# A change to a kernel

A Trainium2 kernel in raw Bass. Each change is traced through the code before it is run; then its result is given, and at the end why.

## The inputs

From the reference program:

~~~python
D_MODEL = 1024
BATCH = 1
SEQ = 256
DEPTH = 2
CONV_WIDTH = D_MODEL // 2
CONV_K = 3
N_HEADS = 8
QK_NOPE_DIM = 64
QK_ROPE_DIM = 32
V_HEAD_DIM = 64
QK_HEAD_DIM = QK_NOPE_DIM + QK_ROPE_DIM
Q_LORA_RANK = 256
KV_LORA_RANK = 128
ROPE_THETA = 10000.0
Q_BLOCK = 128
N_BRANCHES = 2
IN_COLS = 3 * CONV_WIDTH + Q_LORA_RANK + KV_LORA_RANK + QK_ROPE_DIM + N_BRANCHES * D_MODEL
N_EXPERTS = 16
N_GROUPS = 4
EXPERTS_PER_GROUP = N_EXPERTS // N_GROUPS
TOP_K = 2
D_EXPERT = 256
D_SHARED = 256
EPS = 1e-6
kernel_name = "hybrid_conv_mla_grouped_moe_adaln_encoder"
_drawn_inputs = setup_inputs
def setup_inputs(seed: int = 0) -> dict:
    key = jax.random.key(seed)
    ks = jax.random.split(key, 32)
    f32 = jnp.float32
    def nrm(k, shape, fan_in, mult=1.0):
        return jax.random.normal(k, shape, f32) * (mult * fan_in ** -0.5)
    def gain(k, shape):
        return 1.0 + 0.02 * jax.random.normal(k, shape, f32)
    x = jax.random.normal(ks[0], (BATCH, SEQ, D_MODEL), f32)
    c = jax.random.normal(ks[1], (BATCH, D_MODEL), f32)
    offset = jax.random.randint(ks[2], (BATCH, 1), 0, SEQ, dtype=jnp.int32)
    positions = jnp.broadcast_to(jnp.arange(SEQ, dtype=jnp.int32)[None, :], (BATCH, SEQ)) + offset
    L = DEPTH
    return {
        'x': x,
        'c': c,
        'positions': positions,
        'w_ada': nrm(ks[3], (L, D_MODEL, 6 * D_MODEL), D_MODEL, 0.5),
        'b_ada': 0.01 * jax.random.normal(ks[4], (L, 6 * D_MODEL), f32),
        'g_mix': gain(ks[5], (L, D_MODEL)),
        'g_ffn': gain(ks[6], (L, D_MODEL)),
        'w_in': nrm(ks[7], (L, D_MODEL, IN_COLS), D_MODEL),
        'conv_w': nrm(ks[8], (L, CONV_K, CONV_WIDTH), CONV_K),
        'g_q_a': gain(ks[9], (L, Q_LORA_RANK)),
        'w_uq': nrm(ks[10], (L, Q_LORA_RANK, N_HEADS * QK_HEAD_DIM), Q_LORA_RANK),
        'g_kv_a': gain(ks[11], (L, KV_LORA_RANK)),
        'w_ukv': nrm(ks[12], (L, KV_LORA_RANK, N_HEADS * (QK_NOPE_DIM + V_HEAD_DIM)), KV_LORA_RANK),
        'g_qn': gain(ks[13], (L, QK_HEAD_DIM)),
        'g_kn': gain(ks[14], (L, QK_HEAD_DIM)),
        'w_conv_out': nrm(ks[15], (L, CONV_WIDTH, D_MODEL), CONV_WIDTH),
        'w_attn_out': nrm(ks[16], (L, N_HEADS * V_HEAD_DIM, D_MODEL), N_HEADS * V_HEAD_DIM),
        'w_o': nrm(ks[17], (L, D_MODEL, D_MODEL), D_MODEL),
        'w_router': nrm(ks[18], (D_MODEL, N_EXPERTS), D_MODEL),
        'b_router': 0.01 * jax.random.normal(ks[19], (N_EXPERTS,), f32),
        'w_e_gate': nrm(ks[20], (L, N_EXPERTS, D_MODEL, D_EXPERT), D_MODEL),
        'w_e_up': nrm(ks[21], (L, N_EXPERTS, D_MODEL, D_EXPERT), D_MODEL),
        'w_e_down': nrm(ks[22], (L, N_EXPERTS, D_EXPERT, D_MODEL), D_EXPERT),
        'w_s_gate': nrm(ks[23], (L, D_MODEL, D_SHARED), D_MODEL),
        'w_s_up': nrm(ks[24], (L, D_MODEL, D_SHARED), D_MODEL),
        'w_s_down': nrm(ks[25], (L, D_SHARED, D_MODEL), D_SHARED),
    }
def setup_inputs(seed=0):
    import zlib
    import numpy as np
    out = dict(_drawn_inputs(seed))
    spreads = {}
    factors = {'g_q_a': 8.0, 'g_kv_a': 5.121, 'g_qn': 8.0, 'g_kn': 8.0}
    for name, (base, spread) in spreads.items():
        noise = np.random.default_rng([zlib.crc32(name.encode()), seed]).standard_normal(out[name].shape)
        drawn = base * np.exp(spread * noise) if base else spread * noise
        out[name] = __import__('jax').numpy.asarray(drawn.astype(out[name].dtype))
    for name, factor in factors.items():
        out[name] = (out[name] * factor).astype(out[name].dtype)
    return out
~~~

## The kernel

This version passes the check below. Parts that the changes do not touch are left out, as marked.

~~~python
from contextlib import ExitStack
import numpy as np
import concourse.bass as bass
from concourse import mybir
from concourse.alu_op_type import AluOpType as ALU
ACT = mybir.ActivationFunctionType
AX = mybir.AxisListType
F32 = mybir.dt.float32
BF16 = mybir.dt.bfloat16
I32 = mybir.dt.int32
F32R = mybir.dt.float32r
P = 128
EPS = 1e-6
ROPE_THETA = 10000.0
BANK = 512
SLOTS = 64
HIGH_BITS = -4096
CHUNK = 4096
RING = 5
class Signal:
    def __init__(self, sem, per_layer=1):
        self.sem, self.per_layer = sem, per_layer
    def __call__(self, layer, n=1):
        return self.sem, layer * self.per_layer + n
def trunk(nc, x, c, positions, w_ada, b_ada, g_mix, g_ffn, w_in, conv_w, g_q_a, w_uq, g_kv_a, w_ukv,
          g_qn, g_kn, w_conv_out, w_attn_out, w_o, w_router, b_router, w_e_gate, w_e_up, w_e_down,
          w_s_gate, w_s_up, w_s_down, out):
    _, S, D = x.shape
    L = w_in.shape[0]
    CW = w_conv_out.shape[1]
    QR, KR = w_uq.shape[1], w_ukv.shape[1]
    E, F = w_e_gate.shape[1], w_e_gate.shape[3]
    DH = g_qn.shape[1]
    NH = w_uq.shape[2] // DH
    VD = w_attn_out.shape[1] // NH
    ND = w_ukv.shape[2] // NH - VD
    RD = DH - ND
    HALF = RD // 2
    GRP = 4
    EPG = E // GRP
    T = S // P
    C = D // P
    NB = CW // P
    LAT = QR + KR + RD
    QB = QR // P
    PAIRS = E // 2
    GROUPS = S // SLOTS
    EXTRAS = 8
    assert 2 * S // SLOTS <= EXTRAS
    ITERS = EXTRAS // 2
    SCALE = DH ** -0.5
    FC = F // P
    UNITS = 22
    F_LOADED = 6 * 16
# ... lines 55 to 59 left out
    with ExitStack() as ctx:
        def sb(name, shape, dt=F32):
            return ctx.enter_context(nc.sbuf_tensor(name, shape, dt))
        def signal(name, per_layer=1):
            return Signal(ctx.enter_context(nc.semaphore(name)), per_layer)
# ... lines 65 to 73 left out
        ada_bias = sb("ada_bias", [P, 2, BANK])
        mod_cols = sb("mod_cols", [P, 2, 3, 2 * C])
        gain = sb("gain", [P, 2, 2, C])
        ident = sb("ident", [P, P])
        tri = sb("tri", [P, P], BF16)
        ones = sb("ones", [P, P], BF16)
        slot_id = sb("slot_id", [P, SLOTS])
        count_up = sb("count_up", [P, E + 1])
        lower = sb("lower", [P, GRP, EPG])
        b_router_sb = sb("b_router_sb", [P, E])
        head_gain = sb("head_gain", [P, L, 2, DH])
        NPRM = 2 * C + QB + 1 + 3 * NB
        cols = sb("cols", [P, L * NPRM])
        c_act = sb("c_act", [P, C, 32])
# ... lines 88 to 115 left out
        def over(name, start, shape):
            nc.sbuf_base = start
            t = nc.alloc_sbuf_tensor(name, shape, F32R)
            nc.sbuf_base = work_end
            return t
        def work_address(a):
            return work_end - 4 * (17928 - a)
        def part(a, *shape):
            n = int(np.prod(shape))
            names = "abcd"[:len(shape)]
            v = work[:, a:a + n]
            if len(shape) == 1:
                return v
            return v.rearrange(f"p ({' '.join(names)}) -> p {' '.join(names)}",
                               **{k: s for k, s in zip(names, shape)})
        xn = part(0, T, D)
        merged = part(0, C, S)
        cc_tmp = part(2048, 2, BANK)
        u = part(3072, NB, S + 2)
        yc = part(4104, NB, S)
        qk = part(5128, T, 2, NH, DH)
        sq = part(8200, 2 * NH, DH)
        lat_n = part(8200, T, QR + KR)
        v_sb = part(9736, T, NH, VD)
        qkT = part(10760, 2, 2, S)
        tanh_b = part(11784, C, S)
        oT = part(13832, NH // 2, S)
        probs = part(14856, 2, T, S)
        rot_tmp = part(14856, 4, 2 * NH, HALF)
        probsT = part(15880, 2, T, S)
# ... lines 146 to 168 left out
        NF = E * (GROUPS - 1)
        LEAD = 32
# ... lines 171 to 180 left out
        psum = ctx.enter_context(nc.psum_tensor("psum", [P, 8, BANK], F32))
# ... lines 182 to 190 left out
        consts = signal("consts_ready")
# ... lines 192 to 194 left out
        c_tanh = signal("c_tanh_ready")
        c_ready = signal("c_act_ready")
        angles_ready = signal("angles_ready")
        rope_ready = signal("cos_sin_ready")
        dve = signal("vector_step_done")
        pool = signal("pool_step_done")
        ada_sums = signal("ada_sums")
        ada_row_ready = signal("ada_row_ready")
        ada_turned = signal("ada_turned")
        mod_ready = signal("mod_columns_ready")
        gate_ready = signal("gate_row_ready", 2)
        gain_ready = signal("gain_ready", 2)
        x_squares = signal("x_squares_ready", 2)
# ... lines 208 to 222 left out
        unit_psum = signal("unit_in_psum", UNITS)
# ... lines 224 to 296 left out
        chunks, number = [], {}
        def chunk(key, pieces, freed_by):
            number[key] = len(chunks)
            chunks.append((pieces, freed_by))
        def ada_chunks(s, parts=range(4)):
            w = w_ada[s // 3, :, (s % 3) * 4 * BANK:(s % 3 + 1) * 4 * BANK].rearrange("(c p) n -> p c n", p=P)
            for i in parts:
                chunk(("ada", s, i), [(2, 0, 0, w[:, 2 * i:2 * i + 2, :])], ada_sums(0, 4 * s + i + 1))
        def in_chunk(l, key, a, n, freed_by):
            chunk((key, l), [(C, 0, 0, w_in[l, :, a:a + n].rearrange("(c p) n -> p c n", p=P))], freed_by)
        ada_chunks(0)
        for l in range(L):
            in_chunk(l, "lat", o_lat, LAT, lat_psum(l, T))
            in_chunk(l, "cc", o_cc, CW, unit_psum(l, 3))
# ... lines 311 to 340 left out
            for k in range(3):
                chunk(("extra", l, k), [], moe_psum(l))
        def slot(key, k):
            return ring[:, number[key] % RING, :].rearrange("p (k n) -> p k n", k=k)
        def loaded(key):
            n = number[key]
            return slot_loaded[n % RING].sem, 16 * len(pieces_before(n))
        def pieces_before(n):
            return [q for i in range(n % RING, n + 1, RING) for q in chunks[i][0]]
        PRM = {}
# ... lines 351 to 355 left out
        NROWS = at
        def col(name, l, i, n=1):
            return cols[:, PRM[name, l] + i:PRM[name, l] + i + n]
# ... lines 359 to 362 left out
        def _(sp):
            sp.wait_ge(c_loaded.sem, 16)
            def load_pair(l, j):
                slots = [ring[:, number["extra", l, k] % RING, :] for k in range(3)]
                for k in range(2):
                    e = sp.value_load(extra_expert[0:1, bass.ds(2 * j + k, 1)], min_val=0, max_val=E - 1)
                    dst = slots[k].rearrange("p (c n) -> p c n", c=C)
                    for at, w in ((0, w_e_gate), (F, w_e_up)):
                        sp.dma_start(dst[:, :, at:at + F], w[l, bass.ds(e, 1)].rearrange("e (c p) n -> p (e c) n", p=P)) \
                            .then_inc(x_loaded_w.sem, 16)
                    dst = slots[2].rearrange("p (k n) -> p k n", k=2 * FC)
                    sp.dma_start(dst[:, k * FC:(k + 1) * FC, :],
                                 w_e_down[l, bass.ds(e, 1)].rearrange("e (c p) n -> p (e c) n", p=P)) \
                        .then_inc(x_loaded_w.sem, 16)
            def load_first_extras(l):
                for k in range(3):
                    sp.wait_ge(*chunks[number["extra", l, k] - RING][1])
                sp.wait_ge(*extras_ready(l))
                listed = sp.value_load(n_extras[0:1, 0:1], min_val=0, max_val=EXTRAS)
                with sp.If(listed > 0):
                    load_pair(l, 0)
                return listed
            def load_further_extras(l, listed):
                before = sp.value_load(passes_before[0:1, 0:1], min_val=0, max_val=L * ITERS)
                with sp.Fori(1, ITERS) as j:
                    with sp.If(listed > 2 * j):
                        sp.wait_ge(x_free.sem, j + before + 1)
                        load_pair(l, j)
            for n, (pieces, _) in enumerate(chunks):
                for l in range(L):
                    if n == number["extra", l, 0]:
                        listed = load_first_extras(l)
                    if n == number["extra", l, 2] + RING - 2:
                        load_further_extras(l, listed)
                if n >= RING and pieces:
                    sp.wait_ge(*chunks[n - RING][1])
                for rows, a, at, src in pieces:
                    width = src.shape[2]
                    dst = ring[:, n % RING, :].rearrange("p (k n) -> p k n", k=rows)[:, a:a + src.shape[1], at:at + width]
                    sp.dma_start(dst, src).then_inc(slot_loaded[n % RING].sem, 16)
                if n == 0:
                    sp.dma_start(x_sb[:, :, :], x[0].rearrange("(t p) d -> p t d", p=P)).then_inc(x_loaded.sem, 16)
                if n == 1:
                    sp.wait_ge(params_loaded.sem, 16 * (9 + T))
                for l in range(L):
                    if n == number["cc", l]:
                        if l:
                            sp.wait_ge(*up_psum(l - 1, 2 * T))
                        sp.dma_start(uq_sb, w_uq[l].rearrange("(c p) n -> p c n", p=P)).then_inc(latw_loaded.sem, 16)
                        sp.dma_start(ukv_sb, w_ukv[l]).then_inc(latw_loaded.sem, 16)
                    if n == number["shared", l]:
                        if l:
                            sp.wait_ge(*s_down_psum(l - 1))
                        sp.dma_start(sdown_sb[:, :, :], w_s_down[l].rearrange("(c p) n -> p c n", p=P)) \
                            .then_inc(sdown_loaded.sem, 16)
            load_further_extras(L - 1, listed)
            sp.wait_ge(*moe_added(L - 1))
            sp.dma_start(out[0].rearrange("(t p) d -> p t d", p=P), x_sb[:, :, :]).then_inc(out_stored.sem, 16)
            sp.wait_ge(out_stored.sem, 16)
        @block.gpsimd
        def _(gp):
            step = [0]
            def link(ins):
                step[0] += 1
                ins.then_inc(pool.sem, 1)
                gp.wait_ge(pool.sem, step[0])
            link(gp.memset(ident[:, :], 0.0))
            gp.affine_select(out=ident[:, :], in_=ident[:, :], compare_op=ALU.not_equal, fill=1.0, base=0,
                             pattern=[[-1, P]], channel_multiplier=1).then_inc(consts.sem, 1)
            link(gp.memset(tri[:, :], 1.0))
            gp.affine_select(out=tri[:, :], in_=tri[:, :], compare_op=ALU.is_gt, fill=0.0, base=0,
                             pattern=[[1, P]], channel_multiplier=-1).then_inc(consts.sem, 1)
            gp.memset(ones[:, :], 1.0).then_inc(consts.sem, 1)
            gp.iota(ids_i, pattern=[[1, SLOTS]], base=-2 * S, channel_multiplier=0).then_inc(consts.sem, 1)
            gp.iota(count_i, pattern=[[1, E + 1]], base=0, channel_multiplier=0).then_inc(consts.sem, 1)
            gp.memset(minus_half[:, :], -0.5).then_inc(consts.sem, 1)
            gp.wait_ge(*consts(0, 6))
            def power(l, n, width):
                gp.wait_ge(*ms_ready(l, n))
                gp.tensor_tensor(rstd[:, 0:width], mean_sq[:, 0:width], minus_half[:, 0:width], ALU.pow) \
                    .then_inc(rstd_ready.sem, 1)
                gp.wait_ge(*rstd_ready(l, n))
            def gates(l, which):
                gp.wait_ge(*ada_row_ready(0, 3 * l + 2 + which))
                if l:
                    gp.wait_ge(*(mix_added if which == 0 else moe_added)(l - 1))
                first = 0 if which == 0 else 2
                for j in range(2):
                    q = 32 * (first + j)
                    ins = gp.partition_broadcast(gate_rows[:, which, j * BANK:(j + 1) * BANK], ada_row[q:q + 1, :], P)
                    if j == 0:
                        link(ins)
                ins.then_inc(gate_ready.sem, 1)
                gp.wait_ge(*gate_ready(l, which + 1))
            for l in range(L):
                power(l, 1, T)
                power(l, 2, 2 * T)
                power(l, 3, 2 * NH)
                power(l, 4, 2 * NH)
                gates(l, 0)
                gates(l, 1)
                power(l, 5, T)
        @block.scalar
        def _(act):
            def load_bias(s):
                if s >= 2:
                    act.wait_ge(*ada_row_ready(0, s - 1))
                for j in range(4):
                    a = ((s % 3) * 4 + j) * BANK
                    act.dma_start(ada_bias[32 * j:32 * j + 32, s % 2, :],
                                  b_ada[s // 3, a:a + BANK].partition_broadcast(32)) \
                        .then_inc(bias_loaded[s % 2].sem, 16)
# ... lines 475 to 494 left out
            def mod_columns(s, bank):
                act.wait_ge(*ada_turned(0, s + 1))
                src = psum[:, bank, :].rearrange("p (b j r) -> p j b r", b=4, r=32)[:, :, :, 0]
                nc.scalar.activation(mod_cols[:, (s // 3) % 2, s % 3, :].rearrange("p (j b) -> p j b", b=4), src,
                                     ACT.Identity).then_inc(mod_ready.sem, 1)
                if s + 2 < 3 * L:
                    load_bias(s + 2)
            def square_x(l, which):
                if which:
                    act.wait_ge(*mix_added(l))
                elif l:
                    act.wait_ge(*moe_added(l - 1))
                else:
                    act.wait_ge(x_loaded.sem, 16)
                for t in range(T):
                    ins = nc.scalar.activation(xn[:, t, :], x_sb[:, t, :], ACT.Square, accum_out=sumsq[:, t, 0:1])
                ins.then_inc(x_squares.sem, 1)
            def modulate_half(l, which):
                act.wait_ge(*gain_ready(l, which + 1))
                for b in range(2):
                    act.wait_ge(*xnT_ready(l, 4 * which + b + 1))
                    for k in range(2):
                        q = 2 * b + k
                        ins = nc.scalar.activation(hT[:, q, :], psum[:, 3 + b, k * S:(k + 1) * S], ACT.Identity,
                                                   bias=sh_of(l, which)[:, q:q + 1],
                                                   scale=gain[:, l % 2, which, q:q + 1])
                ins.then_inc(hT_act.sem, 1)
# ... lines 522 to 526 left out
            for l in range(L):
# ... lines 528 to 536 left out
                def copy_cc(j):
                    act.wait_ge(*unit_psum(l, 2 * j + 1))
                    nc.scalar.activation(cc_tmp[:, j, :], psum[:, 0, :], ACT.Identity).then_inc(cc_ready.sem, 1)
# ... lines 540 to 560 left out
                def square_qk(t):
                    act.wait_ge(*qkv_copied(l, 2 * t + 2))
                    act.wait_ge(*lat_ready(l, t + 1))
                    if t:
                        act.wait_ge(*ms_ready(l, 3))
                    nc.scalar.activation(sq[:, :, :], qk[:, t].rearrange("p a h d -> p (a h) d"), ACT.Square) \
                        .then_inc(qk_squares.sem, 1)
                def copy_ya(j):
                    act.wait_ge(*unit_psum(l, 7 + j))
                    nc.scalar.activation(merged[:, 2 * j:2 * j + 2, :].rearrange("p c s -> p (c s)"),
                                         psum[:, j % 2, :], ACT.Identity, scale=0.5).then_inc(ya_ready.sem, 1)
                def tanh_unit(n):
                    act.wait_ge(*unit_psum(l, n + 1))
                    if n < 14:
                        j = n - 10
                        if j >= 2:
                            act.wait_ge(*ga_used(l, j - 1))
                        nc.scalar.activation(tanh_a[:, j % 2, :], psum[:, n % 2, :], ACT.Tanh, scale=0.5) \
                            .then_inc(ga_tanh.sem, 1)
                    else:
                        j = n - 14
                        nc.scalar.activation(tanh_b[:, 2 * j:2 * j + 2, :].rearrange("p c s -> p (c s)"),
                                             psum[:, n % 2, :], ACT.Tanh, scale=0.5).then_inc(gb_tanh.sem, 1)
# ... lines 584 to 590 left out
                def copy_qkT(h):
                    act.wait_ge(*qkT_psum(l, h + 1))
                    if h >= 2:
                        act.wait_ge(*scores_psum(l, h - 1))
                    nc.scalar.activation(qkT[0:DH, h % 2].rearrange("p a s -> p (a s)"), psum[0:DH, 2, :],
                                         ACT.Identity).then_inc(qkT_ready.sem, 1)
                copy_qkT(0)
                for h in range(NH):
# ... lines 599 to 604 left out
                        ins = nc.scalar.activation(probs[:, h % 2, t, :], psum[:, 4 + h % 2, t * S:(t + 1) * S], ACT.Exp,
                                                   bias=bias_m[:, h % 2, t:t + 1], scale=SCALE,
                                                   accum_out=denom[:, h % 2, t:t + 1])
                    ins.then_inc(exp_done.sem, 1)
                    if h < 7:
                        tanh_unit(11 + h)
                    if h == 4:
                        mod_columns(3 * l + 1, 3)
                    act.wait_ge(*pT_psum(l, h + 1))
                    if h >= 2:
                        act.wait_ge(*pv_psum(l, h - 1))
                    nc.scalar.activation(probsT[:, h % 2].rearrange("p a s -> p (a s)"), psum[:, 6, :],
                                         ACT.Identity).then_inc(pT_ready.sem, 1)
                mod_columns(3 * l + 2, 3)
                square_x(l, 1)
                modulate_half(l, 1)
                if l + 1 < L:
                    mod_columns(3 * l + 3, 7)
                act.wait_ge(*router_psum(l))
                nc.scalar.activation(router_out[0:E, :], psum[0:E, 5, 0:S], ACT.Identity).then_inc(router_copied.sem, 1)
# ... lines 625 to 643 left out
                def copy_y(i):
                    act.wait_ge(*down_psum(l, 2 * i + 1))
                    nc.scalar.activation(y[:, 0:BANK], psum[:, 7, :], ACT.Identity).then_inc(y_act.sem, 1)
# ... lines 647 to 679 left out
        def _(ve):
            step = [0]
            def link(ins):
                step[0] += 1
                ins.then_inc(dve.sem, 1)
                ve.wait_ge(dve.sem, step[0])
            for i in range(HALF):
                nc.vector.memset(freq[:, i:i + 1], float(np.float32(ROPE_THETA ** (-i / HALF))))
            nc.vector.memset(passes_f[:, :], 0.0)
            link(nc.vector.memset(lower[:, :, :], 0.0))
            for i in range(1, GRP):
                ins = nc.vector.memset(lower[:, i, 0:i], 1.0)
            link(ins)
            ve.wait_ge(*consts(0, 6))
            nc.vector.tensor_copy(slot_id[:, :], ids_i)
            link(nc.vector.tensor_copy(count_up[:, :], count_i))
            ve.wait_ge(*c_tanh(0))
            link(nc.vector.scalar_tensor_tensor(out=c_tmp[:, 1, :], in0=c_tmp[:, 0, :], scalar=1.0,
                                                in1=psum[:, 5, 0:C], op0=ALU.add, op1=ALU.mult))
            nc.vector.tensor_scalar(c_act[:, :, :], c_tmp[:, 1, :].unsqueeze(2).broadcast_to([P, C, 32]), 0.5, None,
# ... lines 700 to 722 left out
            def mean_squares(l, n, outs):
                for k, (dst, src, width) in enumerate(outs):
                    ins = nc.vector.tensor_scalar(dst, src, 1.0 / width, EPS, ALU.mult, ALU.add)
                ins.then_inc(ms_ready.sem, 1)
                ve.wait_ge(*rstd_ready(l, n))
            def norm_x(l, which):
                ve.wait_ge(*x_squares(l, which + 1))
                mean_squares(l, 5 if which else 1, [(mean_sq[:, 0:T], sumsq[:, :, 0], D)])
                for t in range(T):
                    ins = nc.vector.tensor_scalar(xn[:, t, :], x_sb[:, t, :], rstd[:, t:t + 1], None, ALU.mult)
                ins.then_inc(xn_ready.sem, 1)
            def add_bias(s, bank):
                ve.wait_ge(*ada_sums(0, 4 * s + 4))
                ve.wait_ge(bias_loaded[s % 2].sem, 64 * (s // 2 + 1))
                if s:
                    ve.wait_ge(*ada_turned(0, s))
                    if s % 3 == 0:
                        ve.wait_ge(*gate_ready(s // 3 - 1, 2))
                    elif s % 3 == 2:
                        ve.wait_ge(*gate_ready(s // 3, 1))
                nc.vector.tensor_tensor(ada_row[:, :], psum[:, bank, :], ada_bias[:, s % 2, :], ALU.add) \
                    .then_inc(ada_row_ready.sem, 1)
            def gains(s):
                l, k = divmod(s, 3)
                ve.wait_ge(*mod_ready(0, s + 1))
                which = 0 if k == 0 else 1
                nc.vector.scalar_tensor_tensor(out=gain[:, l % 2, which, :], in0=sc_of(l, which), scalar=1.0,
                                               in1=col("g_ffn" if which else "g_mix", l, 0, C),
                                               op0=ALU.add, op1=ALU.mult).then_inc(gain_ready.sem, 1)
                ve.wait_ge(*gain_ready(l, which + 1))
            def modulate_half(l, which):
                for b in range(2, 4):
                    ve.wait_ge(*xnT_ready(l, 4 * which + b + 1))
                    for k in range(2):
                        q = 2 * b + k
                        ins = nc.vector.tensor_scalar(hT[:, q, :], psum[:, 3 + b, k * S:(k + 1) * S],
                                                      gain[:, l % 2, which, q:q + 1], sh_of(l, which)[:, q:q + 1],
                                                      ALU.mult, ALU.add)
                ins.then_inc(hT_dve.sem, 1)
# ... lines 762 to 767 left out
            for l in range(L):
# ... lines 769 to 782 left out
                for j in range(2):
                    ve.wait_ge(*cc_ready(l, j + 1))
                    ve.wait_ge(*unit_psum(l, 2 * j + 2))
                    nc.vector.tensor_tensor(u[:, 2 * j:2 * j + 2, 1:S + 1],
                                            psum[:, 1, :].rearrange("p (c s) -> p c s", c=2),
# ... lines 788 to 799 left out
                for j in range(2):
                    ve.wait_ge(*unit_psum(l, 5 + j))
                    nc.vector.tensor_tensor(yc[:, 2 * j:2 * j + 2, :], psum[:, j, :].rearrange("p (c s) -> p c s", c=2),
                                            yc[:, 2 * j:2 * j + 2, :], ALU.mult).then_inc(conv_ready.sem, 1)
# ... lines 804 to 825 left out
                def gate_a(j):
                    ve.wait_ge(*ga_tanh(l, j + 1))
                    ve.wait_ge(*ya_ready(l, j + 1))
                    m = merged[:, 2 * j:2 * j + 2, :].rearrange("p c s -> p (c s)")
                    nc.vector.scalar_tensor_tensor(out=m, in0=tanh_a[:, j % 2, :], scalar=1.0, in1=m,
                                                   op0=ALU.add, op1=ALU.mult).then_inc(ga_used.sem, 1)
                def copy_oT(j):
                    ve.wait_ge(*pv_psum(l, 2 * j + 2))
                    nc.vector.tensor_copy(oT[:, j, :], psum[:, 7, 0:S]).then_inc(oT_ready.sem, 1)
                gate_a(0)
                for h in range(NH):
                    ve.wait_ge(*scores_psum(l, h + 1))
                    link(nc.vector.tensor_reduce(top[:, h % 2, :], psum[:, 4 + h % 2, :].rearrange("p (t s) -> p t s", t=T),
                                                 AX.X, ALU.max))
                    nc.vector.tensor_scalar(bias_m[:, h % 2, :], top[:, h % 2, :], -SCALE, None, ALU.mult) \
                        .then_inc(bias_ready.sem, 1)
                    ve.wait_ge(*exp_done(l, h + 1))
                    link(nc.vector.reciprocal(denom[:, h % 2, :], denom[:, h % 2, :]))
                    for t in range(T):
                        ins = nc.vector.tensor_scalar(probs[:, h % 2, t, :], probs[:, h % 2, t, :],
                                                      denom[:, h % 2, t:t + 1], None, ALU.mult)
                    ins.then_inc(probs_ready.sem, 1)
                    if h < 3:
                        gate_a(1 + h)
                    if h == 3:
                        add_bias(3 * l + 1, 3)
                    if h >= 2 and h % 2 == 0:
                        copy_oT(h // 2 - 1)
                add_bias(3 * l + 2, 3)
                copy_oT(NH // 2 - 1)
                gains(3 * l + 2)
                for j in range(4):
                    ve.wait_ge(*unit_psum(l, 19 + j))
                    ve.wait_ge(*gb_tanh(l, j + 1))
                    nc.vector.scalar_tensor_tensor(out=cc_tmp[:, j % 2, :],
                                                   in0=tanh_b[:, 2 * j:2 * j + 2, :].rearrange("p c s -> p (c s)"),
                                                   scalar=1.0, in1=psum[:, j % 2, :], op0=ALU.add, op1=ALU.mult) \
                        .then_inc(yb_gated.sem, 1)
                    ve.wait_ge(*yb_gated(l, j + 1))
                    m = merged[:, 2 * j:2 * j + 2, :].rearrange("p c s -> p (c s)")
                    nc.vector.scalar_tensor_tensor(out=m, in0=cc_tmp[:, j % 2, :], scalar=0.5, in1=m,
                                                   op0=ALU.mult, op1=ALU.add).then_inc(merged_ready.sem, 1)
                def add_gated(which, sig, order, done):
                    ve.wait_ge(*gate_ready(l, which + 1))
                    for n, (t, half) in enumerate(order):
                        if sig is mix_psum:
                            ve.wait_ge(*sig(l, n + 1))
                        tmp = cc_tmp[:, n % 2, :]
                        xs = x_sb[:, t, half * BANK:(half + 1) * BANK]
                        link(nc.vector.tensor_tensor(tmp, psum[:, 2 * t + half, :],
                                                     gate_rows[:, which, half * BANK:(half + 1) * BANK], ALU.mult))
                        ins = nc.vector.tensor_tensor(xs, xs, tmp, ALU.add)
                    ins.then_inc(done.sem, 1)
                add_gated(0, mix_psum, [(t, h) for h in range(2) for t in range(T)], mix_added)
                norm_x(l, 1)
                if l + 1 < L:
                    add_bias(3 * l + 3, 7)
                modulate_half(l, 1)
                if l + 1 < L:
                    gains(3 * l + 3)
                nc.vector.tensor_scalar(x_masked.bitcast(I32), xn.bitcast(I32), HIGH_BITS, None, ALU.bitwise_and) \
                    .then_inc(masked_ready.sem, 1)
# ... lines 888 to 890 left out
                R = lambda k: r_small[:, k, :]
# ... lines 892 to 896 left out
                def first_ranks(values, groups, n, rank):
                    full = [P, groups, n, n]
                    v = values.rearrange("p (g i) -> p g i", i=n)
                    vi, vj = v.unsqueeze(3).broadcast_to(full), v.unsqueeze(2).broadcast_to(full)
                    low = lower[:, :, :].unsqueeze(1).broadcast_to(full)
                    a, b, d = (pairwise[:, k, 0:groups] for k in range(3))
                    nc.vector.tensor_tensor(a, vj, vi, ALU.is_gt)
                    link(nc.vector.tensor_tensor(b, vj, vi, ALU.is_equal))
                    link(nc.vector.tensor_tensor(d, b, low, ALU.mult))
                    link(nc.vector.tensor_tensor(b, a, d, ALU.add))
                    link(nc.vector.tensor_reduce(rank.rearrange("p (g i) -> p g i", i=n), b, AX.X, ALU.add))
# ... lines 908 to 1050 left out
                ve.wait_ge(*moe_psum(l))
                add_gated(1, moe_psum, [(t, h) for t in range(T) for h in range(2)], moe_added)
        @block.tensor
        def _(pe):
            def turn(dst, src):
                return nc.tensor.transpose(dst, src, ident[0:src.shape[0], 0:src.shape[0]])
            def ada_products(s, bank, parts=range(4)):
                for i in parts:
                    pe.wait_ge(*loaded(("ada", s, i)))
                    w = slot(("ada", s, i), 2)
                    for k in range(2):
                        q = 2 * i + k
                        for j in range(4):
                            ins = nc.tensor.matmul(psum[32 * j:32 * j + 32, bank, :], c_act[:, q, :],
                                                   w[:, k, j * BANK:(j + 1) * BANK], start=q == 0, stop=q == C - 1)
                    ins.then_inc(ada_sums.sem, 1)
            def ada_turn(s, bank):
                pe.wait_ge(*ada_row_ready(0, s + 1))
                for b in range(4):
                    ins = turn(psum[:, bank, b * P:(b + 1) * P], ada_row[:, b * P:(b + 1) * P])
                ins.then_inc(ada_turned.sem, 1)
            def turn_x(l, which):
                pe.wait_ge(*xn_ready(l, which + 1))
                for b in range(4):
                    for k in range(2):
                        for t in range(T):
                            q = 2 * b + k
                            ins = turn(psum[:, 3 + b, k * S + t * P:k * S + (t + 1) * P], xn[:, t, q * P:(q + 1) * P])
                    ins.then_inc(xnT_ready.sem, 1)
            def unit(l, n, w, src, k, a):
                b = n % 2
                if n >= 2:
                    pe.wait_ge(*bank_emptied(l, n))
                for m in range(2):
                    for q in range(k):
                        ins = nc.tensor.matmul(psum[:, b, m * S:(m + 1) * S], w[:, q, a + m * P:a + (m + 1) * P],
                                               src[:, q, :], start=q == 0, stop=q == k - 1)
                ins.then_inc(unit_psum.sem, 1)
            def bank_emptied(l, n):
                p = n - 2
# ... lines 1091 to 1097 left out
                    return ya_ready(l, p - 5)
                if p < 14:
                    return ga_tanh(l, p - 9)
                if p < 18:
                    return gb_tanh(l, p - 13)
                return yb_gated(l, p - 17)
            pe.wait_ge(*consts(0, 6))
            pe.wait_ge(c_loaded.sem, 16)
            turn(psum[:, 5, 0:C], c_rows).then_inc(c_psum.sem, 1)
            pe.wait_ge(*c_ready(0))
            ada_products(0, 7)
            pe.wait_ge(params_loaded.sem, 16 * (9 + T))
            turn(psum[:, 6, 0:NROWS], rows[0:NROWS, :]).then_inc(cols_psum.sem, 1)
            ada_turn(0, 7)
            for l in range(L):
                turn_x(l, 0)
                pe.wait_ge(*hT_act(l, 1))
                pe.wait_ge(*hT_dve(l, 1))
                pe.wait_ge(*loaded(("lat", l)))
                w = slot(("lat", l), C)
                for t in range(T):
# ... lines 1119 to 1122 left out
                def conv_unit(n, key, a):
                    pe.wait_ge(*loaded((key, l)))
                    unit(l, n, slot((key, l), C), hT, C, a)
                conv_unit(0, "cc", 0)
# ... lines 1127 to 1133 left out
                conv_unit(3, "cx", S)
                def up_q(t, bank):
                    for a, n in ((0, BANK), (BANK, NH * DH - BANK)):
                        for q in range(QB):
                            ins = nc.tensor.matmul(psum[:, bank + a // BANK, 0:n], latT[:, q, t * P:(t + 1) * P],
                                                   uq_sb[:, q, a:a + n], start=q == 0, stop=q == QB - 1)
                    ins.then_inc(up_psum.sem, 1)
                def up_kv(t, bank):
                    for a in range(2):
                        ins = nc.tensor.matmul(psum[:, bank + a, :], latT[:, QB, t * P:(t + 1) * P],
                                               ukv_sb[:, a * BANK:(a + 1) * BANK], start=True, stop=True)
                    ins.then_inc(up_psum.sem, 1)
# ... lines 1146 to 1158 left out
                def gate_unit(n):
                    key = ("ga%d" if n < 14 else "gb%d") % ((n - 10) % 4 // 2)
                    pe.wait_ge(*loaded((key, l)))
                    unit(l, n, slot((key, l), C), hT, C, (n % 2) * S)
                def turn_qk(h):
                    if h:
                        pe.wait_ge(*qkT_ready(l, h))
                    for a in range(2):
                        for t in range(T):
                            ins = turn(psum[0:DH, 2, a * S + t * P:a * S + (t + 1) * P], qk[:, t, a, h, :])
                    ins.then_inc(qkT_psum.sem, 1)
                def turn_probs(h):
                    pe.wait_ge(*probs_ready(l, h + 1))
                    if h:
                        pe.wait_ge(*pT_ready(l, h))
                    for k in range(T):
                        for t in range(T):
                            ins = turn(psum[:, 6, k * S + t * P:k * S + (t + 1) * P],
                                       probs[:, h % 2, t, k * P:(k + 1) * P])
                    ins.then_inc(pT_psum.sem, 1)
                def apply_probs(h):
                    pe.wait_ge(*pT_ready(l, h + 1))
                    if h >= 2 and h % 2 == 0:
                        pe.wait_ge(*oT_ready(l, h // 2))
                    a = (h % 2) * VD
                    for k in range(T):
                        ins = nc.tensor.matmul(psum[a:a + VD, 7, 0:S], v_sb[:, k, h, :], probsT[:, h % 2, k, :],
                                               start=k == 0, stop=k == T - 1)
                    ins.then_inc(pv_psum.sem, 1)
# ... lines 1188 to 1191 left out
                for h in range(NH):
# ... lines 1193 to 1198 left out
                        ins = nc.tensor.matmul(psum[:, 4 + h % 2, t * S:(t + 1) * S],
                                               qkT[0:DH, h % 2, 0, t * P:(t + 1) * P], qkT[0:DH, h % 2, 1, :],
                                               start=True, stop=True)
                    ins.then_inc(scores_psum.sem, 1)
                    if h < 7:
                        gate_unit(11 + h)
                    if h < 4:
                        ada_products(3 * l + 1, 3, [h])
                    elif h == 4:
                        ada_turn(3 * l + 1, 3)
                    else:
                        if h == 5:
                            pe.wait_ge(*mod_ready(0, 3 * l + 2))
                        ada_products(3 * l + 2, 3, [h - 5] if h < 7 else [2, 3])
                    turn_probs(h)
                    if h:
                        apply_probs(h - 1)
                ada_turn(3 * l + 2, 3)
                apply_probs(NH - 1)
                pe.wait_ge(*oT_ready(l, NH // 2))
                pe.wait_ge(*loaded(("attn", l)))
                for j in range(4):
                    unit(l, 18 + j, slot(("attn", l), NB), oT, NB, j * S)
                pe.wait_ge(*merged_ready(l, 4))
                pe.wait_ge(*mod_ready(0, 3 * l + 3))
                for half in range(2):
                    pe.wait_ge(*loaded((f"wo{half}", l)))
                    w = slot((f"wo{half}", l), C)
                    for t in range(T):
                        for q in range(C):
                            ins = nc.tensor.matmul(psum[:, 2 * t + half, :], merged[:, q, t * P:(t + 1) * P], w[:, q, :],
                                                   start=q == 0, stop=q == C - 1)
                        ins.then_inc(mix_psum.sem, 1)
                if l + 1 < L:
                    ada_products(3 * l + 3, 7)
                turn_x(l, 1)
                if l + 1 < L:
                    ada_turn(3 * l + 3, 7)
                pe.wait_ge(*hT_act(l, 2))
                pe.wait_ge(*hT_dve(l, 2))
                for q in range(C):
                    ins = nc.tensor.matmul(psum[0:E, 5, 0:S], router_sb[:, q, :], hT[:, q, :], start=q == 0,
                                           stop=q == C - 1)
                ins.then_inc(router_psum.sem, 1)
                pe.wait_ge(*loaded(("shared", l)))
                w = slot(("shared", l), C)
                def shared_block(m, bank, sig=None):
                    for q in range(C):
                        ins = nc.tensor.matmul(psum[:, bank, (m % FC) * S:(m % FC + 1) * S], w[:, q, m * P:(m + 1) * P],
                                               hT[:, q, :], start=q == 0, stop=q == C - 1)
                    if sig:
                        ins.then_inc(sig.sem, 1)
# ... lines 1251 to 1258 left out
                if l + 1 < L:
                    pe.wait_ge(*mod_ready(0, 3 * l + 4))
                nc.tensor.matmul(psum[:, 7, 0:E], tri[:, :], sel_b[:, 0, :], start=True, stop=True)
                nc.tensor.matmul(psum[:, 7, E:2 * E], ones[:, :], sel_b[:, 0, :], start=True, stop=False)
# ... lines 1263 to 1317 left out
                def turn_act(i):
                    pe.wait_ge(*act_ready(l, i + 1))
                    if i:
                        pe.wait_ge(*y_dve(l, i))
                    for q in range(FC):
                        ins = turn(psum[:, 6, q * P:(q + 1) * P], e_act[:, i % 2, q * P:(q + 1) * P])
                    ins.then_inc(aT_psum.sem, 1)
# ... lines 1325 to 1338 left out
                def add_tokens(i):
                    pe.wait_ge(*y_act(l, i + 1))
                    pe.wait_ge(*y_dve(l, i + 1))
                    for t in range(T):
                        for half in range(2):
                            ins = nc.tensor.matmul(psum[:, 2 * t + half, :], combT[:, i, t * P:(t + 1) * P],
                                                   y[:, half * BANK:(half + 1) * BANK], start=False,
                                                   stop=i == PAIRS - 1)
                    ins.then_inc(added_psum.sem, 1)
# ... lines 1348 to 1410 left out
_INS = ["x", "c", "positions", "w_ada", "b_ada", "g_mix", "g_ffn", "w_in", "conv_w", "g_q_a", "w_uq", "g_kv_a",
        "w_ukv", "g_qn", "g_kn", "w_conv_out", "w_attn_out", "w_o", "w_router", "b_router", "w_e_gate", "w_e_up",
        "w_e_down", "w_s_gate", "w_s_up", "w_s_down"]
def kernel(**inputs):
# ... lines 1415 to 1418 left out
    for name in _INS:
        a = np.ascontiguousarray(inputs[name])
        arrays[f"in_{name}"] = a
        args.append(nc.dram_tensor(f"in_{name}", a.shape, mybir.dt.from_np(a.dtype), kind="ExternalInput").ap())
    shape = arrays["in_x"].shape
    args.append(nc.dram_tensor("out_0", shape, F32, kind="ExternalOutput").ap())
# ... lines 1425 to 1428 left out
~~~

## The check

Each version is built for the chip and then run in the instruction-level simulator with its race detector on. The run must end, and the outputs must be finite and agree with the reference within bounds. A version can fail by a data race, a semaphore race, a deadlock, NaN or inf, wrong values, a read of memory that it has not written, or a refusal by the build. The simulator fills memory that was never written with NaN and refuses most reads of bytes that still belong to an earlier tile.

## Change 1, to the kernel above

~~~diff
--- before.py
+++ after.py
@@ -77,6 +77,7 @@
         ident = sb("ident", [P, P])
         tri = sb("tri", [P, P], BF16)
         ones = sb("ones", [P, P], BF16)
+        ones_f = sb("ones_f", [P, 32])
         slot_id = sb("slot_id", [P, SLOTS])
         count_up = sb("count_up", [P, E + 1])
         lower = sb("lower", [P, GRP, EPG])
@@ -136,6 +137,7 @@
         qk = part(5128, T, 2, NH, DH)
         sq = part(8200, 2 * NH, DH)
         lat_n = part(8200, T, QR + KR)
+        ada_acc = part(3072, 4 * BANK)
         v_sb = part(9736, T, NH, VD)
         qkT = part(10760, 2, 2, S)
         tanh_b = part(11784, C, S)
@@ -198,7 +200,9 @@
         rope_ready = signal("cos_sin_ready")
         dve = signal("vector_step_done")
         pool = signal("pool_step_done")
-        ada_sums = signal("ada_sums")
+        ada_products_done = signal("ada_products_done", 4)
+        ada_scaled = signal("ada_rows_scaled", 8)
+        ada_in_psum = signal("ada_in_psum", 2)
         ada_row_ready = signal("ada_row_ready")
         ada_turned = signal("ada_turned")
         mod_ready = signal("mod_columns_ready")
@@ -301,7 +305,8 @@
         def ada_chunks(s, parts=range(4)):
             w = w_ada[s // 3, :, (s % 3) * 4 * BANK:(s % 3 + 1) * 4 * BANK].rearrange("(c p) n -> p c n", p=P)
             for i in parts:
-                chunk(("ada", s, i), [(2, 0, 0, w[:, 2 * i:2 * i + 2, :])], ada_sums(0, 4 * s + i + 1))
+                chunk(("ada", s, i), [(2, 0, 0, w[:, 2 * i:2 * i + 2, :])],
+                      ada_scaled(s // 3, 4 * (s % 3) - 3 + i) if s % 3 else ada_products_done(s // 3, i + 1))
         def in_chunk(l, key, a, n, freed_by):
             chunk((key, l), [(C, 0, 0, w_in[l, :, a:a + n].rearrange("(c p) n -> p c n", p=P))], freed_by)
         ada_chunks(0)
@@ -433,10 +438,11 @@
             gp.affine_select(out=tri[:, :], in_=tri[:, :], compare_op=ALU.is_gt, fill=0.0, base=0,
                              pattern=[[1, P]], channel_multiplier=-1).then_inc(consts.sem, 1)
             gp.memset(ones[:, :], 1.0).then_inc(consts.sem, 1)
+            gp.memset(ones_f[:, :], 1.0).then_inc(consts.sem, 1)
             gp.iota(ids_i, pattern=[[1, SLOTS]], base=-2 * S, channel_multiplier=0).then_inc(consts.sem, 1)
             gp.iota(count_i, pattern=[[1, E + 1]], base=0, channel_multiplier=0).then_inc(consts.sem, 1)
             gp.memset(minus_half[:, :], -0.5).then_inc(consts.sem, 1)
-            gp.wait_ge(*consts(0, 6))
+            gp.wait_ge(*consts(0, 7))
             def power(l, n, width):
                 gp.wait_ge(*ms_ready(l, n))
                 gp.tensor_tensor(rstd[:, 0:width], mean_sq[:, 0:width], minus_half[:, 0:width], ALU.pow) \
@@ -608,14 +614,14 @@
                     ins.then_inc(exp_done.sem, 1)
                     if h < 7:
                         tanh_unit(11 + h)
-                    if h == 4:
+                    if h == 5:
                         mod_columns(3 * l + 1, 3)
                     act.wait_ge(*pT_psum(l, h + 1))
                     if h >= 2:
                         act.wait_ge(*pv_psum(l, h - 1))
                     nc.scalar.activation(probsT[:, h % 2].rearrange("p a s -> p (a s)"), psum[:, 6, :],
                                          ACT.Identity).then_inc(pT_ready.sem, 1)
-                mod_columns(3 * l + 2, 3)
+                mod_columns(3 * l + 2, 4)
                 square_x(l, 1)
                 modulate_half(l, 1)
                 if l + 1 < L:
@@ -690,7 +696,7 @@
             for i in range(1, GRP):
                 ins = nc.vector.memset(lower[:, i, 0:i], 1.0)
             link(ins)
-            ve.wait_ge(*consts(0, 6))
+            ve.wait_ge(*consts(0, 7))
             nc.vector.tensor_copy(slot_id[:, :], ids_i)
             link(nc.vector.tensor_copy(count_up[:, :], count_i))
             ve.wait_ge(*c_tanh(0))
@@ -732,7 +738,7 @@
                     ins = nc.vector.tensor_scalar(xn[:, t, :], x_sb[:, t, :], rstd[:, t:t + 1], None, ALU.mult)
                 ins.then_inc(xn_ready.sem, 1)
             def add_bias(s, bank):
-                ve.wait_ge(*ada_sums(0, 4 * s + 4))
+                ve.wait_ge(*(ada_in_psum(s // 3, s % 3) if s % 3 else ada_products_done(s // 3, 4)))
                 ve.wait_ge(bias_loaded[s % 2].sem, 64 * (s // 2 + 1))
                 if s:
                     ve.wait_ge(*ada_turned(0, s))
@@ -832,6 +838,21 @@
                 def copy_oT(j):
                     ve.wait_ge(*pv_psum(l, 2 * j + 2))
                     nc.vector.tensor_copy(oT[:, j, :], psum[:, 7, 0:S]).then_inc(oT_ready.sem, 1)
+                def scale_rows(s, i, parts=range(2)):
+                    ve.wait_ge(*loaded(("ada", s, i)))
+                    w = slot(("ada", s, i), 2)
+                    for k in parts:
+                        q = 2 * i + k
+                        if q == 0:
+                            ins = nc.vector.tensor_scalar(ada_acc, w[:, 0, :], c_act[:, 0, 0:1], None, ALU.mult)
+                        else:
+                            ins = nc.vector.scalar_tensor_tensor(out=ada_acc, in0=w[:, k, :], scalar=c_act[:, q, 0:1],
+                                                                 in1=ada_acc, op0=ALU.mult, op1=ALU.add)
+                        if k == 0:
+                            link(ins)
+                        else:
+                            ins.then_inc(ada_scaled.sem, 1)
+                            ve.wait_ge(*ada_scaled(s // 3, 4 * (s % 3) - 3 + i))
                 gate_a(0)
                 for h in range(NH):
                     ve.wait_ge(*scores_psum(l, h + 1))
@@ -847,13 +868,17 @@
                     ins.then_inc(probs_ready.sem, 1)
                     if h < 3:
                         gate_a(1 + h)
-                    if h == 3:
-                        add_bias(3 * l + 1, 3)
+                    if h < 4:
+                        if h == 0:
+                            ve.wait_ge(*unit_psum(l, 10))
+                        scale_rows(3 * l + 1, h)
+                    elif h < 7:
+                        if h == 4:
+                            add_bias(3 * l + 1, 3)
+                        scale_rows(3 * l + 2, h - 4)
                     if h >= 2 and h % 2 == 0:
                         copy_oT(h // 2 - 1)
-                add_bias(3 * l + 2, 3)
                 copy_oT(NH // 2 - 1)
-                gains(3 * l + 2)
                 for j in range(4):
                     ve.wait_ge(*unit_psum(l, 19 + j))
                     ve.wait_ge(*gb_tanh(l, j + 1))
@@ -865,6 +890,10 @@
                     m = merged[:, 2 * j:2 * j + 2, :].rearrange("p c s -> p (c s)")
                     nc.vector.scalar_tensor_tensor(out=m, in0=cc_tmp[:, j % 2, :], scalar=0.5, in1=m,
                                                    op0=ALU.mult, op1=ALU.add).then_inc(merged_ready.sem, 1)
+                    if j < 2:
+                        scale_rows(3 * l + 2, 3, [j])
+                add_bias(3 * l + 2, 4)
+                gains(3 * l + 2)
                 def add_gated(which, sig, order, done):
                     ve.wait_ge(*gate_ready(l, which + 1))
                     for n, (t, half) in enumerate(order):
@@ -1054,8 +1083,8 @@
         def _(pe):
             def turn(dst, src):
                 return nc.tensor.transpose(dst, src, ident[0:src.shape[0], 0:src.shape[0]])
-            def ada_products(s, bank, parts=range(4)):
-                for i in parts:
+            def ada_products(s, bank):
+                for i in range(4):
                     pe.wait_ge(*loaded(("ada", s, i)))
                     w = slot(("ada", s, i), 2)
                     for k in range(2):
@@ -1063,7 +1092,13 @@
                         for j in range(4):
                             ins = nc.tensor.matmul(psum[32 * j:32 * j + 32, bank, :], c_act[:, q, :],
                                                    w[:, k, j * BANK:(j + 1) * BANK], start=q == 0, stop=q == C - 1)
-                    ins.then_inc(ada_sums.sem, 1)
+                    ins.then_inc(ada_products_done.sem, 1)
+            def ada_reduce(s, bank):
+                pe.wait_ge(*ada_scaled(s // 3, 4 * (s % 3)))
+                for j in range(4):
+                    ins = nc.tensor.matmul(psum[32 * j:32 * j + 32, bank, :], ones_f[:, :],
+                                           ada_acc[:, j * BANK:(j + 1) * BANK], start=True, stop=True)
+                ins.then_inc(ada_in_psum.sem, 1)
             def ada_turn(s, bank):
                 pe.wait_ge(*ada_row_ready(0, s + 1))
                 for b in range(4):
@@ -1101,7 +1136,7 @@
                 if p < 18:
                     return gb_tanh(l, p - 13)
                 return yb_gated(l, p - 17)
-            pe.wait_ge(*consts(0, 6))
+            pe.wait_ge(*consts(0, 7))
             pe.wait_ge(c_loaded.sem, 16)
             turn(psum[:, 5, 0:C], c_rows).then_inc(c_psum.sem, 1)
             pe.wait_ge(*c_ready(0))
@@ -1202,26 +1237,24 @@
                     ins.then_inc(scores_psum.sem, 1)
                     if h < 7:
                         gate_unit(11 + h)
-                    if h < 4:
-                        ada_products(3 * l + 1, 3, [h])
-                    elif h == 4:
+                    if h == 4:
+                        ada_reduce(3 * l + 1, 3)
+                    elif h == 5:
                         ada_turn(3 * l + 1, 3)
-                    else:
-                        if h == 5:
-                            pe.wait_ge(*mod_ready(0, 3 * l + 2))
-                        ada_products(3 * l + 2, 3, [h - 5] if h < 7 else [2, 3])
                     turn_probs(h)
                     if h:
                         apply_probs(h - 1)
-                ada_turn(3 * l + 2, 3)
                 apply_probs(NH - 1)
                 pe.wait_ge(*oT_ready(l, NH // 2))
                 pe.wait_ge(*loaded(("attn", l)))
                 for j in range(4):
                     unit(l, 18 + j, slot(("attn", l), NB), oT, NB, j * S)
+                ada_reduce(3 * l + 2, 4)
                 pe.wait_ge(*merged_ready(l, 4))
                 pe.wait_ge(*mod_ready(0, 3 * l + 3))
                 for half in range(2):
+                    if half:
+                        ada_turn(3 * l + 2, 4)
                     pe.wait_ge(*loaded((f"wo{half}", l)))
                     w = slot((f"wo{half}", l), C)
                     for t in range(T):
~~~

### Trace

1. The hunks, in order.
- New SBUF tensor `ones_f` [128, 32] fp32.
- `ada_acc = part(3072, 4 * BANK)`: work elements 3072 to 5119, over `cc_tmp`'s end boundary, `u` (3072 to 4103) and `yc` (4104 to 5127).
- `ada_sums` is replaced by `ada_products_done` (4 a layer), `ada_scaled` (8), `ada_in_psum` (2).
- `freed_by` of the ada chunks moves to the new signals.
- GpSimd memsets `ones_f`; `consts` waits go from 6 to 7 on gp, ve, pe.
- ScalarE: `mod_columns(3l+1, 3)` moves to h = 5; `mod_columns(3l+2, ...)` reads bank 4.
- `add_bias` waits on `ada_in_psum` or `ada_products_done`.
- VectorE: new `scale_rows` writes `ada_acc`; `add_bias(3l+1, 3)` moves to h = 4; `add_bias(3l+2, 4)` and `gains(3l+2)` move behind the j loop.
- TensorE: new `ada_reduce` reads `ada_acc`, writes bank 3 or 4; `ada_turn(3l+1, 3)` moves to h = 5; `ada_turn(3l+2, 4)` moves into the `wo` loop at `half` = 1; the h == 5 wait on `mod_ready(0, 3l+2)` goes.

2. Constants. The increments of `consts` are ident, tri, ones, ones_f, two iotas and minus_half: 7, matching the three waits. `ones_f` is written before TensorE passes `consts(0, 7)`.

3. Signal counts. For s = 1, i = 0..3, `4 * (s % 3) - 3 + i` gives 1..4; for s = 2 it gives 5..8; layer 1 adds 8. `scale_rows` increments `ada_scaled` once per chunk, at k = 1. The split call `scale_rows(3l+2, 3, [j])` links at j = 0 and increments to 8 at j = 1. `ada_reduce` waits for 4 and 8. `ada_in_psum(0, 1)` = 1, `(0, 2)` = 2, layer 1 gives 3 and 4. `ada_products_done(1, 4)` = 8 after s = 0 and s = 3. All counts are consistent.

4. Operands. `c_act[:, q, 0:1]` is a [128, 1] pointer scalar; all SBUF inputs start at partition 0. The reduce computes ones_f.T @ ada_acc: [128, 32] against [128, 512], output 32 partitions at 32j, 512 fp32 columns, one bank. The sum over partitions of c[p, q]·w[p, q, n], accumulated over q, equals the old product. Each j has `start=True` in its own quadrant, so the groups are independent. The declarations of `work` and `ring` are left out, so their dtypes are not judged.

5. Does `ada_acc` overwrite live data? `cc_tmp` ends at 3071, outside. `u` and `yc` are written and read on VectorE earlier, in a chain ending in `conv_ready`. TensorE reads `yc` in units 6..9 (`copy_ya` waits `unit_psum(l, 7 + j)`). The first write is preceded by `ve.wait_ge(*unit_psum(l, 10))`, which is the completion of unit 9. Closed by that line. The q == 0 instruction writes all 2048 elements before any read.

6. Is `ada_acc` rewritten for s = 2 before the s = 1 reduce has read it? At h = 4 VectorE runs `add_bias(3l+1, 3)` first, which waits `ada_in_psum(l, 1)`, and only then `scale_rows(3l+2, 0)`. Ordered. Each read-modify-write of `ada_acc` is followed by `link` or the `ada_scaled` self-wait.

7. The attention loop, for cycles.
- h = 0..3: VectorE scales chunks 0..3; `ada_scaled` reaches 4 at the end of VectorE's h = 3, after `probs_ready` 4.
- h = 4: TensorE issues scores, `gate_unit(15)`, then `ada_reduce(1, 3)` with its wait met. VectorE signals `probs_ready` 5 before `add_bias`, and its waits `ada_turned(0, 1)` and `ada_in_psum` 1 are reachable. `ada_row_ready` becomes 2.
- h = 5: TensorE `ada_turn(1, 3)` waits 2, met; `ada_turned` becomes 2. ScalarE `mod_columns(1, 3)` waits `ada_turned(0, 2)` after `exp_done` 6, and TensorE reaches the turn without needing later ScalarE work. `mod_ready` becomes 2.
- h = 7: no ada work on VectorE or TensorE.
No cycle in these lines. The order of the ring chunks is left out, so ring cycles are not judged.

8. Bank 4 for `ada_reduce(3l+2, 4)`. Bank 4 holds scores of even heads, last h = 6. Its readers, the max and the Exp, precede `probs_ready` 7, which `turn_probs(6)` waited on. The reduce is ordered after them. It needs `ada_scaled` 8, given at VectorE's j = 1, which needs `unit_psum(l, 20)`; units 20 and 21 need `yb_gated` 1 and 2, given before each `scale_rows` part. Reachable.

9. The waits after the reduce on TensorE. The diff leaves these lines in this order:
`ada_reduce(3 * l + 2, 4)`, `pe.wait_ge(*merged_ready(l, 4))`, `pe.wait_ge(*mod_ready(0, 3 * l + 3))`, then `for half in range(2): if half: ada_turn(3 * l + 2, 4)`.
For l = 0 the wait is `mod_ready` ≥ 3. Who gives the third increment? `mod_columns(s)` increments once per call: s = 0 gives 1, s = 1 gives 2, s = 2 gives 3. The count agrees with `gains(s)` waiting `mod_ready(0, s + 1)` and with the passing wait `mod_ready(0, 3 * l + 4)` for s = 3l+3. So value 3 comes from `mod_columns(2, 4)`.

10. What does `mod_columns(2, 4)` need? Its first line is `act.wait_ge(*ada_turned(0, s + 1))`, value 3. `ada_turned` is incremented only in `ada_turn`: 1 by `ada_turn(0, 7)`, 2 by `ada_turn(1, 3)` at h = 5, 3 by `ada_turn(2, 4)`. That third call now stands inside the `half` loop, after TensorE's wait on `mod_ready` ≥ 3. Before the change `ada_turn(3 * l + 2, 3)` stood ahead of `apply_probs(NH - 1)`, so the wait, which guarded bank 3 for the `wo` matmuls (`2 * t + half` = 3), could be met.

11. The cycle in layer 0. TensorE stands at `mod_ready` ≥ 3 with value 2. ScalarE stands at `ada_turned` ≥ 3 with value 2. Only TensorE, past its wait, can raise `ada_turned`; only ScalarE, past its wait, can raise `mod_ready`. VectorE finishes `add_bias(2, 4)` and stops in `gains(2)` at `mod_ready` ≥ 3. No timing breaks this cycle.

12. Can a race come earlier? Bank 3 reduce at h = 4: the earlier attention-phase writer of bank 3 was `ada_products` at h = 0, and the reduce is later on the same engine behind the same earlier waits. `add_bias(2, 4)` overwrites `ada_row` after `ada_turned(0, 2)` and `gate_ready(0, 1)`. `gates(0, 0)` waits `ada_row_ready` 2, given at h = 4. It loads `ada_bias[:, 0]` after `bias_loaded[0]` 128, from `load_bias(2)` in `mod_columns(0)`. Ring slots of s = 1, 2 are now read by VectorE, and `freed_by` names `ada_scaled`, its completion. Each of these is ordered.

13. Forecast. Steps 2 to 8 and 12 find no unordered access ahead of the `wo` phase of layer 0. Steps 9 to 11 give a cycle between TensorE's `mod_ready(0, 3 * l + 3)` wait and ScalarE's `ada_turned` wait that holds on every schedule. The run is expected to stop there as a deadlock.

Verdict before the run: it deadlocks (chance of passing: 2 in 100).

### Result

The version deadlocked.

~~~text
DeadlockException: Deadlock detected!
simulate(): machine quiescent with 8 timeline(s) still parked — deadlock:
  Core 0: PE waits for ACT, ACT waits for PE.
  The program has branches, so an instruction said to be still to come may never run.
  Core 0: PE is stuck at I-3099 (EventSemaphore, just before kernel.py:1262): mod_columns_ready (Sem129) is 2 and must be >= 3. ACT I-855 (Activation, kernel.py:504) would add 1, but ACT is stuck at it; 3 more instructions would add to it.
  Core 0: ACT is stuck at I-855 (Activation, kernel.py:504): ada_turned (Sem128) is 2 and must be >= 3. PE I-3120 (Matmult, kernel.py:1085) would add 1, but comes 20 instructions after I-3099, where PE is stuck; 3 more instructions would add to it.
  Core 0: DVE is stuck at I-1606 (TensorScalarPtr, kernel.py:755): mod_columns_ready (Sem129) is 2 and must be >= 3. ACT I-855 (Activation, kernel.py:504) would add 1, but ACT is stuck at it; 3 more instructions would add to it.
  Core 0: SP is stuck at I-107 (DMACopy, kernel.py:407): mixer_out_in_psum (Sem168) is 0 and must be >= 2. PE I-3107 (Matmult, kernel.py:1262) would add 1, but comes 8 instructions after I-3099, where PE is stuck; 7 more instructions would add to it.
  Core 0: PL is stuck at I-638 (TensorTensor, kernel.py:448): mean_squares_ready (Sem133) is 4 and must be >= 5. DVE I-1626 (TensorScalarPtr, kernel.py:731) would add 1, but comes 10 instructions after I-1606, where DVE is stuck; 5 more instructions would add to it.
~~~

## Trying a fix

Steps 9 to 11 found it: PE at I-3099 needs Sem129 `mod_columns_ready` 3 and has 2; ACT at I-855 needs Sem128 `ada_turned` 3, which I-3120 gives 20 instructions later. Bank 3's guard needs only `mod_columns(3 * l + 1, 3)`, count `3 * l + 2`.

~~~diff
--- before.py
+++ after.py
@@ -1252,5 +1252,5 @@
                 ada_reduce(3 * l + 2, 4)
                 pe.wait_ge(*merged_ready(l, 4))
-                pe.wait_ge(*mod_ready(0, 3 * l + 3))
+                pe.wait_ge(*mod_ready(0, 3 * l + 2))
                 for half in range(2):
                     if half:
~~~

The count 2, or 5 in layer 1, comes from h = 5 and covers the last bank 3 read before `wo`. `turn_x(l, 1)` later overwrites bank 4, but `xn_ready` follows `gains(3 * l + 2)`, which waits for that bank's reader. The left-out lines remain a risk: whether the edge columns of `u` under `ada_acc` are rewritten per layer, and which other tensors overlap it. The unreached layer 1 may also hide a fault. Chance of passing: 85 in 100.

The patched version passed the check.

The pass confirms that the value-3 wait was the fault and that no second one shows in either layer; the patched version was not run on a chip. The patch cures the cycle with one changed count and gives up nothing: the turn stays inside the `wo` loop. The forecast's doubts about the edge columns of `u` and other tensors over `ada_acc` concerned left-out lines, and the check found no fault there.

## Why change 1 failed

The rule comes from the code and the message: a wait stalls its engine's stream, so it cannot be met by an increment that depends on a later instruction of that stream.

Before the change, `ada_turn(3 * l + 2, 3)` stood before `apply_probs(NH - 1)`, ahead of TensorE's wait, and that protected these lines. The explicit waits would hang a chip equally.

The trace in hindsight. Steps 9 to 11 decided it. Step 7 says "h = 7: no ada work on VectorE or TensorE", which holds. Its words "with its wait met" at h = 4 say too much: no printed line makes TensorE reach `ada_reduce(1, 3)` after VectorE has raised `ada_scaled` to 4. The wait can be met, which is all that the search for a cycle needs. Step 12's "It loads `ada_bias[:, 0]`" should say that `add_bias(2, 4)` reads it; the count there is right: 64 · (2 // 2 + 1) = 128. Step 1 is wrong to place `ada_acc` over the end of `cc_tmp`: `cc_tmp` ends at 3071 and `ada_acc` starts at 3072, as step 5 says.

Step 5 leaned on left-out lines for the readers of `yc` in units 6 to 9, and it did not ask whether the edge columns of `u` are written again in each layer. The lines of `bank_emptied` that step 8 uses are printed. The ring order and the dtypes of `work` and `ring`, left open in steps 4 and 7, are settled: the patched version leaves them unchanged, was built and ran to its end.

To carry over. When a call that increments a semaphore is moved later in an engine's stream, list every wait it now stands behind and follow each to its producer, checking that none depends on the moved increment. Recount the waited value too when the buffer it guarded has changed bank.
